# A change to a kernel

A Trainium2 kernel in raw Bass. Each change is traced through the code before it is run; then its result is given, and at the end why.

## The inputs

From the reference program:

~~~python
D_MODEL = 1024
BATCH = 1
SEQ = 512
DEPTH = 2
RMS_EPS = 1e-6
SSD_D_INNER = D_MODEL
SSD_HEAD_DIM = 64
SSD_HEADS = SSD_D_INNER // SSD_HEAD_DIM
SSD_GROUPS = 2
SSD_HEADS_PER_GROUP = SSD_HEADS // SSD_GROUPS
SSD_STATE = 128
SSD_CONV = 4
SSD_CONV_DIM = SSD_D_INNER + 2 * SSD_GROUPS * SSD_STATE
SSD_CHUNK = 128
SSD_NORM_EPS = 1e-5
RET_HEADS = 4
RET_QK_DIM = D_MODEL // 2
RET_V_DIM = D_MODEL
RET_QK_HEAD = RET_QK_DIM // RET_HEADS
RET_V_HEAD = RET_V_DIM // RET_HEADS
RET_CHUNK = 128
ROPE_BASE = 10000.0
IN_WIDTHS = (SSD_D_INNER, SSD_CONV_DIM, SSD_HEADS, RET_QK_DIM, RET_QK_DIM, RET_V_DIM, RET_V_DIM)
IN_PROJ_DIM = SSD_D_INNER + SSD_CONV_DIM + SSD_HEADS + 2 * RET_QK_DIM + 2 * RET_V_DIM
MIX_WIDTH = SSD_D_INNER + RET_V_DIM
RWKV_HEAD = 64
RWKV_HEADS = D_MODEL // RWKV_HEAD
RWKV_DECAY_LORA = 64
RWKV_A_LORA = 64
RWKV_GATE_LORA = 160
RWKV_LN_EPS = 64e-5
MOE_GROUPS = 4
MOE_EXPERTS_PER_GROUP = 4
MOE_EXPERTS = MOE_GROUPS * MOE_EXPERTS_PER_GROUP
~~~

The reference program's inputs, by name, type and shape:

~~~text
x: float32 [1, 512, 1024]
norm_mix_w: float32 [2, 1024]
norm_ffn_w: float32 [2, 1024]
norm_final_w: float32 [1024]
w_in_e: float32 [1, 1024, 5648]
ssd_conv_w: float32 [1, 4, 1536]
ssd_conv_b: float32 [1, 1536]
ssd_dt_bias: float32 [1, 16]
ssd_a_log: float32 [1, 16]
ssd_d: float32 [1, 16]
ssd_norm_w: float32 [1, 1024]
w_out_e: float32 [1, 2048, 1024]
rw_mu: float32 [1, 6, 1024]
rw_wr: float32 [1, 1024, 1024]
rw_wk: float32 [1, 1024, 1024]
rw_wv: float32 [1, 1024, 1024]
rw_wo: float32 [1, 1024, 1024]
rw_w0: float32 [1, 1024]
rw_w1: float32 [1, 1024, 64]
rw_w2: float32 [1, 64, 1024]
rw_a0: float32 [1, 1024]
rw_a1: float32 [1, 1024, 64]
rw_a2: float32 [1, 64, 1024]
rw_g1: float32 [1, 1024, 160]
rw_g2: float32 [1, 160, 1024]
rw_kk: float32 [1, 1024]
rw_ka: float32 [1, 1024]
rw_rk: float32 [1, 16, 64]
rw_lnx_w: float32 [1, 1024]
rw_lnx_b: float32 [1, 1024]
moe_wg: float32 [2, 1024, 4]
moe_bg: float32 [2, 4]
moe_we: float32 [2, 1024, 16]
moe_be: float32 [2, 16]
moe_w1: float32 [2, 16, 1024, 512]
moe_w3: float32 [2, 16, 1024, 512]
moe_w2: float32 [2, 16, 512, 1024]
~~~

## The kernel

This version passes the check below. Parts that the changes do not touch are left out, as marked.

~~~python
from contextlib import ExitStack
import concourse.bass as bass
import numpy as np
from concourse import mybir
ALU = mybir.AluOpType
ACT = mybir.ActivationFunctionType
F32 = mybir.dt.float32
I32 = mybir.dt.int32
U32 = mybir.dt.uint32
AX = mybir.AxisListType
P = 128
SEQ, D = 512, 1024
NT = SEQ // P
KD = D // P
HALF = 512
DEPTH = 2
RMS_EPS = 1e-6
S_HEADS, S_HD, S_GROUPS, S_N, S_CONV = 16, 64, 2, 128, 4
S_HPG = S_HEADS // S_GROUPS
XBC_BLOCKS = (D + 2 * S_GROUPS * S_N) // P
# ... lines 21 to 23 left out
W_HEADS, W_HD, W_LORA, G_LORA = 16, 64, 64, 160
# ... lines 25 to 53 left out
PAIRS = ((("x", 0), ("x", HALF)), (("q", 0), ("k", 0)), (("v", 0), ("v", HALF)), (("z", 0), ("z", HALF)), (("g", 0), ("g", HALF)))
PRODUCTS = ("P1", "P5", "P3", "P2", "P6", "P7", "P4")
HK = KD // 2
# ... lines 57 to 71 left out
    before = (i[:, None] < i[None, :])
    after = (i[:, None] > i[None, :])
# ... lines 74 to 89 left out
    half = R_QK // 2
# ... lines 91 to 118 left out
        self.engine, self.sem, self.n = engine, sem, 0
# ... lines 120 to 128 left out
    def wait(self, n=None):
# ... lines 130 to 157 left out
class Norm:
    def __init__(self, t, tag, w_col, xn, ut, ms, banks, used=(None,) * NT, ffn=False):
        self.t, self.w_col, self.xn, self.ut, self.ms, self.banks, self.used = t, w_col, xn, ut, ms, banks, used
        self.s_ms, self.s_root, self.s_inv = (t.semaphore(f"{tag}_{n}") for n in ("ms", "root", "inverse"))
        self.s_part, self.s_copied = (t.semaphore(f"{tag}_{n}") for n in ("partial_logits", "logits_copied")) if ffn else (None, None)
        self.s_xn, self.s_tr, self.s_ev = (t.semaphore(f"{tag}_{n}") for n in ("xn", "transposed", "evacuated"))
# ... lines 164 to 224 left out
    def evacuate(self, dve, m):
        for b in range(2):
            dve.wait_ge(self.s_tr, 2 * m + b + 1)
            self.t.nc.vector.tensor_tensor(self.ut[:, 4 * b:4 * b + 4, m * P:(m + 1) * P],
                                           self.t.bank[self.banks[m][b]][:, :].rearrange("p (k n) -> p k n", k=4),
                                           wide(self.w_col[:, 4 * b:4 * b + 4].unsqueeze(2), P, 4, P), ALU.mult).then_inc(self.s_ev, 1)
class Combine:
    PAIRS = ((0, 1), (3, 4), (5, 6), (7, 2))
    GATHERED = (0, 2, 6, 10)
    ADDED = (6, 10, 14, 16)
    def __init__(self, t, layer, rows):
        self.t, self.rows = t, rows
        sem = lambda n: t.semaphore(f"combine{layer}_{n}")
# ... lines 238 to 240 left out
    def bind(self, room, pos, n_all, turned, y, y2):
        flat = room.rearrange("p k n -> p (k n)")
        take = lambda at, n: flat[:, at:at + n]
        pairs = lambda at: take(at, 2 * NT).rearrange("p (m j) -> p m j", m=NT)
        self.spread = take(0, NT * 4 * 64).rearrange("p (m s r) -> p m s r", m=NT, s=4)
# ... lines 246 to 275 left out
        ch.add(nc.vector.scalar_tensor_tensor(out=self.rel[0], in0=self.gone, scalar=float(FAR), in1=self.pos[:, :, :], op0=ALU.mult, op1=ALU.add))
# ... lines 277 to 325 left out
        for half in range(2):
# ... lines 327 to 345 left out
        self.rows = Combine(t, layer, rows)
# ... lines 347 to 349 left out
        for half in range(2):
# ... lines 351 to 365 left out
class FirstNorm:
# ... lines 367 to 374 left out
    def sync(self, sp):
# ... lines 376 to 379 left out
        for what in self.LOADS:
# ... lines 381 to 388 left out
            else:
                slot = int(what[1])
                kh, c0 = ((0, 2 * HALF), (1, 2 * HALF), (0, 0), (0, HALF))[slot]
# ... lines 392 to 421 left out
def in_proj_phase(t, a, xn, xs, ut, s2, s3, s4, parts, xbc, xc, z, g, v, q, k, dt, bt, qr, kr, qt, kt, kd, tmp, a_dt, cum, ecum, ea):
# ... lines 423 to 425 left out
    early, late = slice(0, HALF // 2), slice(HALF // 2, SEQ)
# ... lines 427 to 431 left out
        for i, (prod, half) in enumerate((prod, half) for prod in PRODUCTS for half in range(2)):
# ... lines 433 to 445 left out
    made = {s: i + 1 for i, s in enumerate(s for s in steps if s[0] != "cum")}
    copied = {s: i + 1 for i, s in enumerate(s for s in steps if s[0] not in ("first", "cum") and s[2] not in ("P2", "P3", "P7"))}
    summed = {s: i + 1 for i, s in enumerate(("sum", p, c, half) for p in range(len(PAIRS)) for c in ("11", "12", "22") for half in range(2))}
# ... lines 449 to 460 left out
    order = list(range(KD, XBC_BLOCKS)) + list(range(KD))
    def result(p, c, half):
        i, j = int(c[0]) - 1, int(c[1]) - 1
        kind, c0 = PAIRS[p][j]
# ... lines 465 to 471 left out
    def banks(p):
        return [(t.bank[6 * (p % 2) + half], t.bank[2 + half], t.bank[4 + half]) for half in range(2)]
    with ExitStack() as c:
        s_parts = t.semaphore("in_dt_parts")
        s_pe = t.semaphore("in_group")
        s_ev = t.semaphore("in_evacuated")
        s_add = t.semaphore("in_sums_added")
# ... lines 479 to 481 left out
        s_dve = t.semaphore("in_dve")
# ... lines 483 to 488 left out
        s_sum = t.semaphore("in_sum")
# ... lines 490 to 493 left out
        def _(sp):
            begin.sync(sp)
            def load(p, part):
                i, j = int(part[0]) - 1, int(part[1]) - 1
                kind, c0 = PAIRS[p][j]
                slot = place[p][part]
# ... lines 500 to 522 left out
        def _(pe):
# ... lines 524 to 566 left out
            def product(p, prod, half):
                a_bank, c_bank, b_bank = banks(p)[half]
                bank = {"P5": c_bank, "P3": c_bank, "P2": b_bank}.get(prod, a_bank)
                begins = prod in ("P1", "P5", "P2")
                u, w = left[prod], slots[place[p][right[prod]]]
                for b in range(2 if p == 0 else 1):
                    for kk in range(HK):
                        if p == 0:
                            n0 = (2 * half + b) * P
                            mm = nc.tensor.matmul(bank[:, b * SEQ // 2:(b + 1) * SEQ // 2], w[:, kk, n0:n0 + P], u[:, kk, :],
                                                  start=begins and b == 0 and kk == 0, stop=b == 1 and kk == HK - 1, skip_group_check=not begins)
                        else:
                            mm = nc.tensor.matmul(bank[:, :], u[:, kk, half * P:(half + 1) * P], w[:, kk, :],
                                                  start=begins and kk == 0, stop=kk == HK - 1, skip_group_check=not begins)
                return mm
# ... lines 582 to 633 left out
        def _(act):
# ... lines 635 to 637 left out
            def gate(p, c, half):
                if PAIRS[p][0][0] in "zg":
                    act.wait_ge(s_add, summed[("sum", p, c, half)])
                    dst = result(p, c, half)
# ... lines 642 to 644 left out
            for step in steps:
# ... lines 646 to 663 left out
                elif kind == "prod":
                    a_bank, c_bank, _ = banks(p)[m]
# ... lines 666 to 676 left out
                    elif prod == "P4":
                        nc.scalar.activation(result(p, "21", m), seen(p, a_bank), ACT.Silu if PAIRS[p][0][0] in "zg" else ACT.Copy).then_inc(s_ev, 1)
# ... lines 679 to 688 left out
                    if p == 1 and prod in PRODUCTS[3:7]:
                        silu(XBC_BLOCKS - KD + 2 * PRODUCTS[3:7].index(prod) + m)
                    if p == 1 and (prod, m) == ("P4", 1):
# ... lines 692 to 694 left out
        def _(pool):
            for p in range(len(PAIRS)):
                part = {n: slots[slot] for n, slot in place[p].items()}
# ... lines 698 to 701 left out
                nc.gpsimd.tensor_tensor(part["12"], part["12"], part["11"], ALU.subtract).then_inc(s_t, 1)
                landed("22")
                pool.wait_ge(s_t, 4 * p + 1)
                pool.wait_ge(s_pe, made[("prod", p, "P3", 1)])
                nc.gpsimd.tensor_tensor(part["22"], part["22"], part["12"], ALU.subtract).then_inc(s_t, 1)
                pool.wait_ge(s_t, 4 * p + 2)
                pool.wait_ge(s_pe, made[("prod", p, "P1", 1)])
                nc.gpsimd.tensor_tensor(part["11"], part["22"], part["11"], ALU.subtract).then_inc(s_t, 1)
# ... lines 710 to 716 stand in the diff
            nc.vector.memset(xbc[:, :, 0:S_CONV - 1], 0.0).then_inc(s_pad, 1)
            begin.vector(dve)
            early_low, early_high, late_low, late_high = left["P1"], left["P2"], left["P5"], left["P4"]
            nc.vector.tensor_tensor(s3, early_low, late_low, ALU.subtract).then_inc(s_left, 1)
            dve.wait_ge(s_left, 1)
            dve.wait_ge(s_pe, made[("bands", 0, None, 0)])
            nc.vector.tensor_tensor(late_low, late_low, late_high, ALU.add).then_inc(s_left, 1)
            dve.wait_ge(s_left, 2)
            nc.vector.tensor_tensor(s2, late_low, early_low, ALU.subtract).then_inc(s_left, 1)
            dve.wait_ge(s_left, 3)
            nc.vector.tensor_tensor(s4, early_high, s2, ALU.subtract).then_inc(s_left, 1)
# ... lines 728 to 739 left out
            def sums(p, c):
                prod, first, column = {"11": ("P2", "P1", 2), "12": ("P6", "P6", 1), "22": ("P7", "P5", 0)}[c]
                for half in range(2):
                    dve.wait_ge(s_pe, made[("prod", p, prod, half)])
                    dve.wait_ge(s_ev, copied[("prod", p, first, half)])
                    dst = result(p, c, half)
                    nc.vector.tensor_tensor(dst, dst, seen(p, banks(p)[half][column]), ALU.add).then_inc(s_add, 1)
            for b in range(KD, XBC_BLOCKS):
                dve.wait_ge(s_ev, copied[("x", 0, None, b - KD)])
# ... lines 749 to 810 left out
def retention_phase(t, qt, kt, kd, v, g, s, state, yraw, y, a_dt, mov):
    nc = t.nc
    gamma = [1.0 - 2.0 ** (-5.0 - h) for h in range(R_HEADS)]
    with ExitStack() as c:
# ... lines 815 to 878 left out
        def _(pool):
            upto = wide(t.common[:, C_UPTO:C_UPTO + P].unsqueeze(1), P, S_HPG, P)
            for u in range(MOV):
                c0 = u * S_HPG
# ... lines 883 to 923 left out
class RetentionEnd:
    def __init__(self, t, yr, g, scratch):
        self.t, self.yr, self.g, self.scratch = t, yr, g, scratch
        self.s_ms, self.s_root, self.s_inv, self.s_done = (t.semaphore(f"ret_end_{n}") for n in ("ms", "root", "inverse", "done"))
# ... lines 928 to 940 left out
        both = self.t.ret_ss[:, NT - 1, :]
        self.t.nc.scalar.activation(both, both, ACT.Sqrt, bias=self.t.eps[:, 0:1]).then_inc(self.s_root, 1)
    def inverse(self, dve):
        dve.wait_ge(self.s_root, 1)
        both = self.t.ret_ss[:, NT - 2:NT, :]
# ... lines 946 to 959 left out
class OutProjection:
    ORDER = [("P1", 0), ("P1", 1), ("P2", 0)] + [(prod, half) for prod in ("P5", "P3") for half in range(2)] + [("P2", 1)] + [
        (prod, half) for prod in ("P6", "P7", "P4") for half in range(2)]
# ... lines 963 to 966 left out
    def __init__(self, t, c, a, y, yr, mt, early_sums, late_sums, first):
        self.t, self.y, self.yr, self.mt, self.first = t, y, yr, mt, first
        self.w = a["w_out_e"][0].rearrange("(j k p) n -> j p k n", p=P, k=KD)
        sem = lambda n: t.semaphore(f"wout_{n}")
        self.s_yr, self.s_yr_ev, self.s_scaled, self.s_tr, self.s_ev = sem("yr_turned"), sem("yr_kept"), sem("ssd_scaled"), sem("turned"), sem("kept")
        self.s_pe, self.s_add, self.s_t, self.s_left = sem("product"), sem("added"), sem("weight_sums"), sem("token_sums")
        self.norm = ffn_norm(t, c, 0, [(2 * (m % 2), 2 * (m % 2) + 1) for m in range(NT)], (None, None, 0, 1))
        self.slots = [t.ring[i // 2][:, i % 2 * HK:(i % 2 + 1) * HK, :] for i in range(4)]
        self.made = {(p, prod, half): i + 1 for i, (p, prod, half) in enumerate(
            (p, prod, half) for p in range(self.SOURCES) for prod, half in (self.ORDER if p == 0 else self.LAST))}
# ... lines 977 to 985 left out
        early, late = slice(0, HALF // 2), slice(HALF // 2, SEQ)
# ... lines 987 to 991 left out
    def load(self, sp, p, part):
        i, j = int(part[0]) - 1, int(part[1]) - 1
        slot = self.place[p][part]
# ... lines 995 to 1027 left out
    def banks(self, p, half):
        return self.t.bank[6 * p + half], self.t.bank[2 + half], self.t.bank[4 + half]
    def product(self, pe, p, prod, half, waits):
        t, nc = self.t, self.t.nc
        a_bank, c_bank, b_bank = self.banks(p, half)
        bank = {"P5": c_bank, "P3": c_bank, "P2": b_bank}.get(prod, a_bank)
        begins = prod in ("P1", "P5", "P2")
        part = self.right[prod]
        if (p, prod) == (0, "P2"):
            waits["y"](pe)
        if (p, prod) == (0, "P5"):
            waits["scores"](pe)
        if prod in ("P1", "P3", "P2"):
            pe.wait_ge(t.s_wout[self.place[p][part]], self.loaded[(p, part)])
        if prod in ("P5", "P6", "P7", "P4"):
            pe.wait_ge(self.s_t, 4 * p + {"P5": 1, "P6": 2, "P7": 3, "P4": 4}[prod])
        if prod in ("P5", "P3"):
            pe.wait_ge(self.s_left, 4 * p + (2 if prod == "P5" else 4))
        if p and prod in ("P5", "P2"):
            pe.wait_ge(self.s_add, self.added[(0, "P3" if prod == "P5" else "P2", half)])
        if p and prod == "P1":
            pe.wait_ge(self.s_ev, KD)
        if prod in ("P3", "P6", "P7", "P4"):
            pe.wait_ge(self.s_add, self.added[(p, {"P3": "P5", "P6": "P1", "P7": "P6", "P4": "P7"}[prod], half)])
        u, w = self.left[p][prod], self.slots[self.place[p][part]]
        for kk in range(HK):
            mm = nc.tensor.matmul(bank[:, :], u[:, kk, half * P:(half + 1) * P], w[:, kk, :],
                                  start=begins and kk == 0, stop=kk == HK - 1, skip_group_check=not begins)
        mm.then_inc(self.s_pe, 1)
# ... lines 1057 to 1059 left out
        for i, (prod, half) in enumerate(self.ORDER):
# ... lines 1061 to 1071 left out
        for prod, half in self.LAST:
# ... lines 1073 to 1102 left out
        owner.tensor_tensor(left["P7"], early_low, late_low, ALU.subtract).then_inc(self.s_left, 1)
# ... lines 1104 to 1106 left out
        owner.tensor_tensor(left["P6"], late_low, early_low, ALU.subtract).then_inc(self.s_left, 1)
        engine.wait_ge(self.s_left, 4 * p + 3)
        owner.tensor_tensor(left["P3"], early_high, left["P6"], ALU.subtract).then_inc(self.s_left, 1)
# ... lines 1110 to 1130 left out
    def add(self, dve, p, prod, half):
        a_bank, c_bank, b_bank = self.banks(p, half)
        bank = {"P5": c_bank, "P3": c_bank, "P2": b_bank}.get(prod, a_bank)
        i, j = (int(n) - 1 for n in self.GOES_TO[prod])
        dve.wait_ge(self.s_pe, self.made[(p, prod, half)])
        before = {"P2": (p, "P1", half), "P6": (p, "P3", half), "P7": (p, "P5", half)}.get(prod)
# ... lines 1137 to 1151 left out
        for prod, half in self.ORDER:
# ... lines 1153 to 1156 left out
        for prod, half in self.LAST:
# ... lines 1158 to 1171 left out
def ssd_phase(t, xc, xs, bt, z, dt, a_dt, mov, ecum, e, xdt, xde, state, decayed, y1, cbm, y, yr, g, ending):
# ... lines 1173 to 1176 left out
    with ExitStack() as c:
# ... lines 1178 to 1189 left out
        s_dve = t.semaphore("ssd_dve")
# ... lines 1191 to 1276 left out
        def _(pool):
            ch = Chain(pool, s_pool)
            for u, (m, gr) in enumerate(steps):
                c0 = m * S_HEADS + gr * S_HPG
# ... lines 1281 to 1298 left out
        def _(dve):
            ch = Chain(dve, s_dve)
            def tail(u):
                m, gr = steps[u]
                c0 = m * S_HEADS + gr * S_HPG
# ... lines 1304 to 1363 left out
def moe(t, a, layer, first, ending):
# ... lines 1365 to 1377 left out
    ut, bank = A["ut"], t.bank
# ... lines 1379 to 1381 left out
    with ExitStack() as c:
        sem = lambda n: t.semaphore(f"moe{layer}_{n}")
# ... lines 1384 to 1403 left out
        oh_g = sb("group", [P, NT, GROUPS])
# ... lines 1405 to 1409 left out
        prod, over = (sb(n, [P, NT, EXPERTS]) for n in ("prod", "over"))
# ... lines 1411 to 1433 left out
        after = ending(t, c)
# ... lines 1435 to 1439 left out
        before, ones = t.common[:, C_BEFORE:C_BEFORE + P], t.common[:, C_ONES:C_ONES + P]
# ... lines 1441 to 1448 left out
        def _(sp):
# ... lines 1450 to 1455 left out
            last = last_visit(sp)
# ... lines 1457 to 1485 left out
        def _(pe):
# ... lines 1487 to 1523 left out
            last = last_visit(pe)
            def hidden(i, first=False):
                if not first:
                    pe.wait_ge(s_xte, STEPS * i + len(FIRST))
                for j in range(4):
# ... lines 1529 to 1536 left out
                    for s in range(2):
                        for k in (2 * j, 2 * j + 1):
                            half, kk = divmod(k, KD // 2)
# ... lines 1540 to 1546 left out
                    for k in (2 * j, 2 * j + 1):
                        half, kk = divmod(k, KD // 2)
# ... lines 1549 to 1616 left out
        def _(act):
# ... lines 1618 to 1621 left out
            last = last_visit(act)
# ... lines 1623 to 1653 left out
        def _(dve):
# ... lines 1655 to 1715 left out
            def begins(first, last):
# ... lines 1717 to 1763 left out
            def picked(pair):
                half, kk = divmod(2 * pair, KD // 2)
# ... lines 1766 to 1832 left out
            last = last_visit(dve)
# ... lines 1834 to 1872 left out
        def _(pool):
# ... lines 1874 to 1892 left out
            last = last_visit(pool)
            with pool.Fori(0, last - 1) as i:
# ... lines 1895 to 1901 left out
            pool.wait_ge(s_st, STORES * 16 * last + STORES * 16)
            pool.wait_ge(s_h, STEPS * last + STEPS)
            pool.sem_inc(s_free, 1)
            ending_rows.gathers(pool)
            pool.wait_ge(s_xa, 32 * last)
            pool.wait_ge(s_xb, 16 * last)
            for loaded in s_w13 + s_w2:
# ... lines 1909 to 1915 stand in the diff
    MID = P // 2 - 1
    BANKS, SUM, BONUS = 5, 6, 7
    DIAG = (5, 6)
    EXPS = 2 * NT + 1
    low, top = slice(0, W_LORA), slice(W_LORA, P)
# ... lines 1921 to 1927 stand in the diff
        s_lora, s_gate = sem("lora_loaded"), sem("gate_loaded")
        s_scaled, s_tanh = sem("mix_scaled"), sem("tanh")
        s_xj, s_pe, s_ev, s_one, s_dve = sem("mix"), sem("group"), sem("evacuated"), sem("one_minus_mu"), sem("proj_dve")
        s_sq, s_sum, s_max, s_root, s_inv = (sem(n) for n in ("key_squares", "key_sums", "key_floored", "key_roots", "key_inverse"))
        s_d, s_p, s_k2, s_bon, s_out, s_pool, s_ends, s_rk = (sem(n) for n in (
            "decay_sums", "decay_exps", "decayed_by_dve", "bonus", "decayed_by_pool", "pool", "ends", "rk"))
        s_rp, s_rev, s_radd, s_rt, s_rs = (sem(n) for n in ("r_product", "r_evacuated", "r_added", "r_weight_sums", "r_token_sums"))
        early, late = slice(0, SEQ // 2), slice(SEQ // 2, SEQ)
        token = [sigma[:, 2 * i:2 * i + 2, :].rearrange("p a (c n) -> p (a c) n", n=SEQ // 2) for i in range(3)]
        left = {"P1": xj[0][:, 0:HK, early], "P2": xj[0][:, HK:KD, early], "P3": token[2], "P4": xj[0][:, HK:KD, late],
                "P5": xj[0][:, 0:HK, late], "P6": token[0], "P7": token[1]}
        part = {f"{i + 1}{j + 1}": t.ring[j][:, i * HK:(i + 1) * HK, :] for i in range(2) for j in range(2)}
        right = {"P1": "11", "P5": "12", "P3": "22", "P2": "21", "P6": "22", "P7": "11", "P4": "21"}
        order = [(prod, half) for prod in ("P1", "P2", "P5", "P3", "P6", "P7", "P4") for half in range(2)]
        made = {step: i + 1 for i, step in enumerate(order)}
        copied = {step: i + 1 for i, step in enumerate((prod, half) for prod in ("P1", "P5", "P6", "P4") for half in range(2))}
# ... lines 1944 to 1949 stand in the diff
            return r[:, b:b + 2, i * SEQ // 2:(i + 1) * SEQ // 2]
        def seen(bank):
            return bank[:, :].rearrange("p (b n) -> p b n", b=2)
        first = Diagonal(t, "rw", u)
# ... lines 1954 to 1957 left out
        def _(sp):
            def half_of(name, half, slot):
                sp.dma_start(t.ring[slot][:, :, :], a[name][0].rearrange("(k p) n -> p k n", p=P)[:, :, half * HALF:(half + 1) * HALF]
                             ).then_inc(s_w[slot], 16)
# ... lines 1962 to 1964 left out
            sp.wait_ge(s_rp, made[("P6", 1)])
            half_of("rw_wk", 0, 1)
            sp.wait_ge(s_rp, made[("P4", 1)])
            half_of("rw_wk", 1, 0)
# ... lines 1969 to 1986 stand in the diff
                pe.wait_ge(s_sq, b + 1)
                if b >= 2:
                    pe.wait_ge(s_max, b - 1)
                nc.tensor.matmul(t.bank[SUM - b % 2][:, :], t.common[:, C_SAME:C_SAME + P], sq[b % 2], start=True, stop=True).then_inc(s_sum, 1)
            def bonus(b):
                pe.wait_ge(s_rk, b + 1)
                for m in range(NT):
                    mm = nc.tensor.matmul(t.bank[BONUS][:, m * W_HEADS + 2 * b:m * W_HEADS + 2 * b + 2], tmp["x"][:, b % 3, m * P:(m + 1) * P],
                                          t.common[:, C_HALF:C_HALF + 2], start=True, stop=True)
                mm.then_inc(s_bon, 1)
            for half in range(2):
                pe.wait_ge(t.s_wr[half], 16)
            def product(prod, half):
                a_bank, c_bank, b_bank = banks[half]
                bank = {"P5": c_bank, "P3": c_bank, "P2": b_bank}.get(prod, a_bank)
                begins = prod in ("P1", "P5", "P2")
                if prod in ("P5", "P3"):
                    pe.wait_ge(s_rs, 2 if prod == "P5" else 4)
                if prod in ("P5", "P6", "P7", "P4"):
                    pe.wait_ge(s_rt, {"P5": 1, "P6": 2, "P7": 3, "P4": 4}[prod])
                if prod in ("P3", "P6", "P7"):
                    pe.wait_ge(s_rev, copied[({"P3": "P5", "P6": "P1", "P7": "P6"}[prod], half)])
                if prod == "P4":
                    pe.wait_ge(s_radd, summed[("22", half)])
                for b in range(2):
                    n0 = (2 * half + b) * P
                    for kk in range(HK):
                        if half == 0 and b == 0 and prod in ("P1", "P2"):
                            pe.wait_ge(s_xj, (HK if prod == "P2" else 0) + kk + 1)
                        mm = nc.tensor.matmul(bank[:, b * SEQ // 2:(b + 1) * SEQ // 2], part[right[prod]][:, kk, n0:n0 + P], left[prod][:, kk, :],
                                              start=begins and b == 0 and kk == 0, stop=b == 1 and kk == HK - 1, skip_group_check=not begins)
                mm.then_inc(s_rp, 1)
            for prod, half in order:
                product(prod, half)
                if (prod, half) == ("P3", 1):
                    pe.wait_ge(s_lora, 16)
                    for k_ in range(KD):
                        pe.wait_ge(s_xj, KD + 2 * k_ + 2)
                        nc.tensor.matmul(t.bank[DOWN_BANK][low, :], down[:, k_, low], xj[1][:, k_, :], start=k_ == 0, stop=k_ == KD - 1)
                        mm = nc.tensor.matmul(t.bank[DOWN_BANK][top, :], down[:, k_, top], k[:, k_, :], start=k_ == 0, stop=k_ == KD - 1)
                    mm.then_inc(s_pe, 1)
            pe.wait_ge(s_rev, len(copied))
            pe.wait_ge(s_radd, len(summed))
            pe.wait_ge(s_tanh, 1)
            pe.wait_ge(s_ev, DOWN + 1)
            for b in range(KD):
                for j, rows in enumerate((low, top)):
                    group(UP + 2 * b + j, P, [(up[rows, b * P:(b + 1) * P], lora[rows, :])])
            pe.wait_ge(s_xj, KD * 4)
            pe.wait_ge(s_gate, 16)
            group(G1, P, [(gate_down[:, k_, 0:P], xj[1][:, k_, :]) for k_ in range(KD)])
            pe.wait_ge(s_ev, G1 + 2 - BANKS)
            for k_ in range(KD):
                for m in range(NT):
                    mm = nc.tensor.matmul(t.bank[(G1 + 1) % BANKS][m * GB:(m + 1) * GB, m * P:(m + 1) * P], gate_down[:, k_, P:P + GB],
                                          xj[1][:, k_, m * P:(m + 1) * P], start=k_ == 0, stop=k_ == KD - 1)
            mm.then_inc(s_pe, 1)
            pe.wait_ge(s_xj, KD * 5)
            for b in range(KD):
                slot = 1 - b // 4
                if b % 4 == 0:
                    pe.wait_ge(s_w[slot], 16)
                group(K0_ + b, P, [(t.ring[slot][:, k_, (b % 4) * P:(b % 4 + 1) * P], xj[0][:, k_, :]) for k_ in range(KD)],
                      between=b - 1 if b else None)
# ... lines 2051 to 2075 stand in the diff
                    rows = slice(m * GB, (m + 1) * GB)
                    nc.tensor.matmul(t.bank[i % BANKS][:, :], sg[rows, 1, m * P:(m + 1) * P], gate_up[rows, D + o:D + o + HALF],
                                     start=False, stop=True).then_inc(s_pe, 1)
        @block.scalar
        def _(act):
            def evacuate(i, dst, func, rows=P, bias=0.0):
                act.wait_ge(s_pe, i + 1)
                kw = {} if func is ACT.Copy else {"bias": bias}
                nc.scalar.activation(dst, t.bank[i % BANKS][0:rows, :], func, **kw).then_inc(s_ev, 1)
            def key_root(b):
                act.wait_ge(s_max, b + 1)
# ... lines 2087 to 2089 left out
            def decays(b):
# ... lines 2091 to 2094 left out
                for m in range(NT):
                    at = slice(b * NT + m, b * NT + m + 1)
                    nc.scalar.activation(pinv[:, m, :], sigma[:, b, m * P:(m + 1) * P], ACT.Exp, bias=keep["up"][:, at], scale=-LOG_DECAY).then_inc(s_p, 1)
                for m in range(NT):
                    at = slice(b * NT + m, b * NT + m + 1)
                    nc.scalar.activation(pt[:, m, 1:], sigma[:, b, m * P:(m + 1) * P], ACT.Exp, bias=keep["down"][:, at], scale=LOG_DECAY).then_inc(s_p, 1)
# ... lines 2101 to 2107 left out
            def keep_result(prod, c_, half):
                a_bank, c_bank, _ = banks[half]
# ... lines 2110 to 2114 left out
            act.wait_ge(s_pe, DOWN + 1)
            nc.scalar.activation(lora[low, :], t.bank[DOWN_BANK][low, :], ACT.Tanh).then_inc(s_tanh, 1)
            nc.scalar.activation(lora[top, :], t.bank[DOWN_BANK][top, :], ACT.Copy).then_inc(s_ev, 1)
            for prod, c_ in (("P6", "12"), ("P4", "21")):
                for half in range(2):
                    keep_result(prod, c_, half)
            for b in range(KD):
                for j, (dst, bias) in enumerate(((sigma, "w0"), (ag, "a0"))):
                    evacuate(UP + 2 * b + j, dst[:, b, :], ACT.Sigmoid, bias=t.col(bias)[:, b:b + 1])
            evacuate(G1, sg[:, 0, :], ACT.Sigmoid)
            act.wait_ge(s_pe, G1 + 2)
            for m in range(NT):
                band = slice(m * GB, (m + 1) * GB)
                ins = nc.scalar.activation(sg[band, 1, m * P:(m + 1) * P], t.bank[(G1 + 1) % BANKS][band, m * P:(m + 1) * P], ACT.Sigmoid)
            ins.then_inc(s_ev, 1)
            for b in range(KD):
                col = SHIFT_V * KD + b
                nc.scalar.activation(xj[1][:, b, :], ut[:, b, :], ACT.Copy, scale=keep["one_minus_mu"][:, col:col + 1]).then_inc(s_scaled, 1)
            for b in range(KD):
                evacuate(K0_ + b, k[:, b, :], ACT.Copy)
                act.wait_ge(s_ev, K0_ + b + 1)
                if b >= 2:
                    act.wait_ge(s_sum, b - 1)
                nc.scalar.activation(sq[b % 2], k[:, b, :], ACT.Square, scale=t.col("kk")[:, b:b + 1]).then_inc(s_sq, 1)
# ... lines 2139 to 2142 left out
                    key_root(b - 1)
                    decays(b - 1)
            key_root(KD - 1)
            decays(KD - 1)
# ... lines 2147 to 2157 stand in the diff
        @block.vector
        def _(dve):
            ch = Chain(dve, s_dve)
            one = keep["one_minus_mu"]
# ... lines 2162 to 2173 left out
            for first_mix, last_mix in ((0, 1), (1, 3)):
# ... lines 2175 to 2179 left out
                if first_mix == 0:
                    dve.wait_ge(s_xj, KD)
                    early_low, early_high, late_low, late_high = left["P1"], left["P2"], left["P5"], left["P4"]
                    nc.vector.tensor_tensor(left["P7"], early_low, late_low, ALU.subtract).then_inc(s_rs, 1)
# ... lines 2184 to 2186 left out
                    nc.vector.tensor_tensor(left["P6"], late_low, early_low, ALU.subtract).then_inc(s_rs, 1)
                    dve.wait_ge(s_rs, 3)
                    nc.vector.tensor_tensor(left["P3"], early_high, left["P6"], ALU.subtract).then_inc(s_rs, 1)
            for c_, last, held, column in (("11", "P2", "P1", 2), ("12", "P6", "P6", 1), ("22", "P7", "P5", 0)):
                for half in range(2):
                    dve.wait_ge(s_rp, made[(last, half)])
                    dve.wait_ge(s_rev, copied[(held, half)])
                    dst = result(c_, half)
# ... lines 2195 to 2210 left out
            dve.wait_ge(s_pe, DOWN + 1)
            mix(xj[1], SHIFT_G)
            dve.wait_ge(s_rp, made[("P4", 1)])
            mix(xj[0], SHIFT_K)
            sums()
            dve.wait_ge(s_pe, G1 + 2)
            for b in range(KD):
                dve.wait_ge(s_scaled, 3 * KD + b + 1)
                shifted(xj[1], SHIFT_V, b)
            def key_inverse(b):
                dve.wait_ge(s_sum, b + 1)
                nc.vector.tensor_scalar(root, t.bank[SUM - b % 2][:, :], 1e-24, None, ALU.max).then_inc(s_max, 1)
                dve.wait_ge(s_root, 2 * b + 2)
                nc.vector.scalar_tensor_tensor(out=kkn[:, b, :], in0=k[:, b, :], scalar=t.col("kk")[:, b:b + 1], in1=root,
                                               op0=ALU.mult, op1=ALU.mult).then_inc(s_inv, 1)
                dve.wait_ge(s_inv, b + 1)
            def products(b):
# ... lines 2228 to 2232 left out
                ch.link(nc.vector.tensor_scalar(k2, ag[:, b, :], 1.0, t.col("ka")[:, b:b + 1], ALU.subtract, ALU.mult))
                ch.link(nc.vector.scalar_tensor_tensor(out=k2, in0=k2, scalar=1.0, in1=k[:, b, :], op0=ALU.add, op1=ALU.mult))
                nc.vector.scalar_tensor_tensor(out=x, in0=r[:, b, :], scalar=t.col("rk")[:, b:b + 1], in1=k2, op0=ALU.mult,
                                               op1=ALU.mult).then_inc(s_rk, 1)
                dve.wait_ge(s_p, EXPS * (b + 1))
# ... lines 2238 to 2246 stand in the diff
            nc.vector.tensor_copy(keep["bonus"], t.bank[BONUS][:, 0:NT * W_HEADS])
            dve.wait_ge(s_k2, 2 * KD)
            dve.wait_ge(s_out, 2 * KD)
# ... lines 2250 to 2255 stand in the diff
            ch = Chain(pool, s_pool)
            for half in range(2):
                pool.wait_ge(t.s_wr[half], 16)
            pool.wait_ge(s_xj, KD)
            nc.gpsimd.tensor_tensor(part["12"], part["12"], part["11"], ALU.subtract).then_inc(s_rt, 1)
            pool.wait_ge(s_rt, 1)
            pool.wait_ge(s_rp, made[("P3", 1)])
            nc.gpsimd.tensor_tensor(part["22"], part["22"], part["12"], ALU.subtract).then_inc(s_rt, 1)
            pool.wait_ge(s_rt, 2)
            nc.gpsimd.tensor_tensor(part["11"], part["22"], part["11"], ALU.subtract).then_inc(s_rt, 1)
            nc.gpsimd.tensor_tensor(part["21"], part["21"], part["22"], ALU.subtract).then_inc(s_rt, 1)
            for b in range(KD):
                pt, pinv = tmp["pt"][:, b % 2, :, 1:], tmp["pinv"][:, b % 2].rearrange("p m n -> p (m n)")
                by_chunk = r[:, b, :].rearrange("p (m n) -> p m n", m=NT)
                pool.wait_ge(s_p, EXPS * (b + 1))
                pool.wait_ge(s_rk, b + 1)
# ... lines 2272 to 2277 stand in the diff
        self.t, self.u = t, u
        self.s_product, self.s_evacuated = t.semaphore(f"{tag}_diagonal"), t.semaphore(f"{tag}_diagonal_evacuated")
        self.s_step, self.s_solved = t.semaphore(f"{tag}_elimination"), t.semaphore(f"{tag}_solved")
        self.turned, self.solved = (u[n].rearrange("p (c n) -> p c n", c=B32) for n in ("turned", "solved"))
    def product(self, sigma, ag, batch, banks, n):
        t = self.t
        m2, b = divmod(n, KD)
        for i in range(P // B32):
            cols = slice((2 * batch + m2) * P + i * B32, (2 * batch + m2) * P + (i + 1) * B32)
            for rr in range(2):
                rows = slice(64 * rr, 64 * rr + 64)
                mm = t.nc.tensor.matmul(t.bank[banks[rr]][i * B32:(i + 1) * B32, n * B32:(n + 1) * B32], sigma[rows, b, cols], ag[rows, b, cols],
                                        start=True, stop=True)
        if n == 2 * KD - 1:
            mm.then_inc(self.s_product, 1)
    def evacuate(self, act, banks):
        act.wait_ge(self.s_product, 1)
        for rr in range(2):
            self.t.nc.scalar.activation(self.u["diag"][:, rr * HALF:(rr + 1) * HALF], self.t.bank[banks[rr]][:, :], ACT.Copy).then_inc(self.s_evacuated, 1)
# ... lines 2297 to 2314 left out
class HeadNorm:
# ... lines 2316 to 2321 left out
        self.order = {}
# ... lines 2323 to 2351 left out
    def bonus(self, m):
        self.dve.wait_ge(self.s_bv, self.begun(m) + 1)
        self.ch.link(self.t.nc.vector.tensor_tensor(self.y[:, m, :], self.y[:, m, :], self.v[:, m, :], ALU.add))
    def gate(self, m):
        self.t.nc.vector.tensor_tensor(self.y[:, m, :], self.y[:, m, :], self.g[:, m, :], ALU.mult).then_inc(self.s_y, 1)
    def squares(self, pool, m):
# ... lines 2358 to 2362 left out
        bonus = self.keep["bonus"][:, m * W_HEADS:(m + 1) * W_HEADS]
        nc.gpsimd.tensor_tensor(self.heads(self.v[:, m, :]), self.heads(self.v[:, m, :]), self.per_head(bonus), ALU.mult).then_inc(self.s_bv, 1)
def rwkv_scan_phase(t, a, sigma, ag, r, k, v, g, btok, ktok, u, state, keep, wo_ring, s_w):
# ... lines 2366 to 2370 left out
    DIAG = (1, 2)
# ... lines 2372 to 2379 left out
    half = lambda rr: slice(64 * rr, 64 * rr + 64)
    quarter = lambda i: slice(B * i, B * i + B)
    with ExitStack() as c:
        sem = lambda n: t.semaphore(f"scan_{n}")
# ... lines 2384 to 2390 left out
        s_up, s_up_e, s_y, s_y_e, s_st = (sem(n) for n in ("update", "update_added", "y", "y_evacuated", "state"))
# ... lines 2392 to 2572 left out
        def _(act):
            def rows_evacuation(first, end):
                for n in range(first, end):
                    _, dst, m, j = todo[n]
# ... lines 2577 to 2627 left out
        def _(dve):
# ... lines 2629 to 2655 left out
            early, middle, late = {}, {}, {}
# ... lines 2657 to 2714 left out
def rwkv_out_phase(t, a, y, v, g, lnw, lnb, sq, mt, ring, s_w, keep, first):
    nc = t.nc
    LAST = NT - 1
    with ExitStack() as c:
        sem = lambda n: t.semaphore(f"out_{n}")
        s_tr, s_ev, s_pe, s_add = sem("transposed"), sem("evacuated"), sem("product"), sem("added")
# ... lines 2721 to 2770 left out
        def _(act):
            def evacuate(m):
                for i in range(2):
                    act.wait_ge(s_tr, 2 * m + i + 1)
                    nc.scalar.activation(mt[:, 4 * i:4 * i + 4, m * P:(m + 1) * P],
                                         t.bank[2 * (m % 2) + i][:, :].rearrange("p (k n) -> p k n", k=4), ACT.Copy).then_inc(s_ev, 1)
# ... lines 2777 to 2814 left out
def rwkv(t, a):
# ... lines 2816 to 2841 left out
    s_w = [t.semaphore(f"wo_loaded{i}") for i in range(2)]
    wo_ring = [t.ring[1], M["ag"]]
    rwkv_scan_phase(t, a, M["sigma"], M["ag"], M["r"], M["k"], V["v"], V["g"], btok, ktok, u, state, keep, wo_ring, s_w)
    first = FirstExpert(t, a, 1)
    rwkv_out_phase(t, a, btok, V["v"], V["g"], u["lnw"], u["lnb"], u["sq"], M["r"], wo_ring, s_w, keep, first)
    return first
class CombinedFinal:
    def __init__(self, t, c, a, out, w, rows, y):
        sem = lambda n: t.semaphore(f"final_{n}")
        self.t, self.out, self.w, self.y, self.final_w = t, out, w, y, a["final_w"]
        self.s_w, self.s_ms, self.s_root, self.s_inv, self.s_y, self.s_out = (sem(n) for n in ("weight", "ms", "root", "inverse", "y", "out"))
        self.ms = c.enter_context(t.nc.sbuf_tensor("final_ms", [P, NT], F32))
        self.rows = Combine(t, DEPTH - 1, rows)
# ... lines 2855 to 2900 left out
def trunk(nc, a, out):
    with ExitStack() as c:
# ... lines 2903 to 2905 left out
        t.cols, t.rows = sb("cols", [P, N_COLS]), sb("rows", [P, N_ROWS])
        t.common, t.l0c = sb("common", [P, C_ALL]), sb("layer0", [P, L0_ALL])
        t.zero = sb("zero", [P, D])
# ... lines 2909 to 2914 left out
        t.weight, t.slot, t.meta = sb("weight", [P, NT, 2]), sb("slot", [P, NT, 2], U32), sb("meta", [1, 1 + 2 * TABLE], I32)
        t.index = sb("index", [P, STEPS], U32)
        t.arena = sb("arena", [P, ARENA])
        t.bank = [c.enter_context(nc.psum_tensor(f"bank{i}", [P, HALF], F32)) for i in range(8)]
# ... lines 2919 to 2930 left out
        ring = views(t, 0, [("r0", (KD, HALF)), ("r1", (KD, HALF))])
        t.ring = [ring["r0"], ring["r1"]]
# ... lines 2933 to 2968 left out
        first = FirstExpert(t, a, 0)
# ... lines 2970 to 2976 left out
        first = rwkv(t, a)
        F = views(t, 0, [("y", (NT, D)), ("free", (NT, D)), ("rows", (2 * NT, D))])
        moe(t, a, 1, first, lambda t, c: CombinedFinal(t, c, a, out, t.zero, F["rows"], F["y"]))
def kernel(**inputs):
# ... lines 2981 to 3004 left out
    first = np.concatenate([f["rw_w1"][0], f["rw_a1"][0]], 1)
# ... lines 3006 to 3008 left out
    arrays["rw_g2"] = np.concatenate([f["rw_g2"][0][:P], np.tile(f["rw_g2"][0][P:], (P // (G_LORA - P), 1))], 1)
# ... lines 3010 to 3020 left out
~~~

## The check

Each version is built for the chip and then run in the instruction-level simulator with its race detector on. The run must end, and the outputs must be finite and agree with the reference within bounds. A version can fail by a data race, a semaphore race, a deadlock, NaN or inf, wrong values, a read of memory that it has not written, or a refusal by the build. The simulator fills memory that was never written with NaN and refuses most reads of bytes that still belong to an earlier tile. The race detector takes semaphore waits and drains, with what follows from them, as order. Queue order serves between TensorE's matmuls and transposes, except in the row-tile case below; on another engine it does not order a compute instruction's write after an earlier compute instruction's read, whatever the distance. It also counts as data races, when nothing orders them, two engines on one PSUM bank and 32-partition quadrant, reads included; two matmuls from different row tiles of one tiling mode into one bank and quadrant; and two Pool instructions in which different Q7 cores both read or both write the same 16 partitions, the cores being counted from each operand's start partition. A wait on an engine's compute instruction covers its earlier compute instructions. Most reads of SBUF or PSUM bytes last written under another tensor's name are refused, padding included.

## Change 1, to the kernel above

~~~diff
--- before.py
+++ after.py
@@ -710,7 +710,6 @@
                 landed("21")
                 pool.wait_ge(s_pe, made[("prod", p, "P2", 1)])
                 nc.gpsimd.tensor_tensor(part["21"], part["21"], part["22"], ALU.subtract).then_inc(s_t, 1)
-            nc.gpsimd.memset(t.zero[:, :], 0.0)
         @block.vector
         def _(dve):
             ch = Chain(dve, s_dve)
@@ -1909,7 +1908,7 @@
                 pool.wait_ge(loaded, 32 * last + 32)
 def rwkv_proj_phase(t, a, ut, xj, sg, lora, weights, sigma, ag, r, k, v, g, kkn, sq, root, tmp, keep, u):
     nc = t.nc
-    DOWN, UP, G1, K0_, V0_, G2 = 0, 1, 17, 19, 27, 35
+    DOWN, UP, G1, K0_, G2 = 0, 1, 17, 19, 27
     SHIFT_R, SHIFT_W, SHIFT_A, SHIFT_G, SHIFT_K, SHIFT_V = 0, 1, 4, 5, 2, 3
     starting = ((SHIFT_R, xj[0]), (SHIFT_W, xj[1]), (SHIFT_A, k))
     GB = G_LORA - P
@@ -1921,7 +1920,7 @@
     down = weights[:, 0:KD * P].rearrange("p (k n) -> p k n", k=KD)
     up = weights[:, KD * P:KD * P + D]
     gate_down = weights[:, KD * P + D:].rearrange("p (k n) -> p k n", k=KD)
-    gate_up = t.ring[1].rearrange("p k n -> p (k n)")[:, 0:2 * D]
+    gate_up = t.ring[0].rearrange("p k n -> p (k n)")[:, HK * HALF:HK * HALF + 2 * D]
     with ExitStack() as c:
         sem = lambda n: t.semaphore(f"rw_{n}")
         s_w = [sem(f"weights{i}") for i in range(2)]
@@ -1944,6 +1943,14 @@
         summed = {step: i + 1 for i, step in enumerate((c_, half) for c_ in ("11", "12", "22") for half in range(2))}
         banks = [(t.bank[half], t.bank[2 + half], t.bank[4 + half]) for half in range(2)]
         DOWN_BANK = SUM
+        s_vp, s_vev, s_vadd, s_vt, s_vs = (sem(n) for n in ("v_product", "v_evacuated", "v_added", "v_weight_sums", "v_token_sums"))
+        v_part = {f"{i + 1}{j + 1}": t.ring[1 - j][:, i * HK:(i + 1) * HK, :] for i in range(2) for j in range(2)}
+        v_right = {"P1": "11", "P5": "12", "P3": "22", "P2": "21", "P6": "12", "P7": "11", "P4": "21"}
+        v_left = {"P1": xj[1][:, 0:HK, early], "P2": xj[1][:, HK:KD, early], "P3": xj[1][:, HK:KD, early], "P4": xj[1][:, HK:KD, late],
+                  "P5": xj[1][:, 0:HK, late], "P6": xj[1][:, 0:HK, early], "P7": t.zero.rearrange("p (k n) -> p k n", k=HK)}
+        def v_result(c_, half):
+            i, j = int(c_[0]) - 1, int(c_[1]) - 1
+            return v[:, 2 * i + half, j * HALF:(j + 1) * HALF]
         def result(c_, half):
             i, j = int(c_[0]) - 1, int(c_[1]) - 1
             b = 4 * j + 2 * half
@@ -1969,18 +1976,17 @@
             for half in range(2):
                 sp.wait_ge(s_pe, K0_ + 4 * half + 4)
                 half_of("rw_wv", half, 1 - half)
-            sp.wait_ge(s_pe, V0_ + 4)
-            sp.dma_start(gate_up, a["rw_g2"]).then_inc(s_w[1], 16)
+            sp.wait_ge(s_vp, made[("P3", 1)])
+            sp.wait_ge(s_vt, 2)
+            sp.dma_start(gate_up, a["rw_g2"]).then_inc(s_w[0], 16)
         @block.tensor
         def _(pe):
-            def group(i, rows, pairs, between=None, spread=None):
+            def group(i, rows, pairs, between=None):
                 if i >= BANKS:
                     pe.wait_ge(s_ev, i - BANKS + 1)
                 for n, (left, right) in enumerate(pairs):
                     if n == 4 and between is not None:
                         key_sums(between)
-                    if spread is not None:
-                        first.product(sigma, ag, 0, DIAG, spread + n)
                     mm = nc.tensor.matmul(t.bank[i % BANKS][0:rows, :], left, right, start=n == 0, stop=n == len(pairs) - 1)
                 mm.then_inc(s_pe, 1)
             def key_sums(b):
@@ -2051,25 +2057,53 @@
                 if b >= 3:
                     bonus(b - 3)
             pe.wait_ge(s_xj, KD * 6)
-            for n in range(2 * NT):
-                half, m = divmod(n, NT)
-                slot = 1 - half
-                if m == 0:
-                    pe.wait_ge(s_w[slot], 32)
-                group(V0_ + n, P, [(xj[1][:, k_, m * P:(m + 1) * P], t.ring[slot][:, k_, :]) for k_ in range(KD)],
-                      between=KD - 1 if n == 0 else None, spread=(n - 3) * KD if n in (3, 4) else None)
-                if n in (0, 2, 3):
-                    bonus(KD - 3 + (0, None, 1, 2)[n])
-                if n == 2:
+            def v_product(prod, half):
+                a_bank, c_bank, b_bank = banks[half]
+                bank = {"P5": c_bank, "P3": c_bank, "P2": b_bank}.get(prod, a_bank)
+                begins = prod in ("P1", "P5", "P2")
+                if prod == "P1":
+                    pe.wait_ge(s_ev, G2 - 1 + half)
+                    pe.wait_ge(s_w[1], 32)
+                if prod == "P2" and half:
+                    pe.wait_ge(s_max, KD)
+                if prod == "P5":
+                    pe.wait_ge(s_vt, 1)
+                if prod in ("P5", "P6", "P3"):
+                    pe.wait_ge(s_vs, {"P5": 2, "P6": 3, "P3": 4}[prod])
+                if prod == "P3" and half == 0:
+                    pe.wait_ge(s_vadd, summed[("11", 1)])
                     pe.wait_ge(s_max, KD)
                     pe.wait_ge(s_k2, 2 * KD)
                     pe.wait_ge(s_out, 2 * KD)
-            pe.wait_ge(s_w[1], 48)
+                if prod in ("P6", "P7", "P4"):
+                    pe.wait_ge(s_vt, {"P6": 2, "P7": 3, "P4": 4}[prod])
+                if prod in ("P3", "P6", "P7"):
+                    pe.wait_ge(s_vev, copied[({"P3": "P5", "P6": "P1", "P7": "P6"}[prod], half)])
+                if prod == "P4":
+                    pe.wait_ge(s_vadd, summed[("22", half)])
+                for kk in range(HK):
+                    if prod == "P1" and half == 0 and kk == 2:
+                        key_sums(KD - 1)
+                    if prod == "P3":
+                        for n in range(2):
+                            first.product(sigma, ag, 0, DIAG, 2 * (half * HK + kk) + n)
+                    mm = nc.tensor.matmul(bank[:, :], v_left[prod][:, kk, half * P:(half + 1) * P], v_part[v_right[prod]][:, kk, :],
+                                          start=begins and kk == 0, stop=kk == HK - 1, skip_group_check=not begins)
+                mm.then_inc(s_vp, 1)
+            for prod, half in order:
+                v_product(prod, half)
+                if (prod, half) in (("P1", 0), ("P1", 1), ("P2", 1)):
+                    bonus(KD - 3 + (("P1", 0), ("P1", 1), ("P2", 1)).index((prod, half)))
+            pe.wait_ge(s_vev, copied[("P6", 1)])
+            pe.wait_ge(s_vadd, len(summed))
+            pe.wait_ge(s_w[0], 48)
             for half in range(2):
                 o = half * HALF
                 for m in range(NT):
                     i = G2 + half * NT + m
                     pe.wait_ge(s_ev, i - BANKS + 1)
+                    if i - G2 < BANKS and i % BANKS < 2:
+                        pe.wait_ge(s_vev, copied[("P4", i % BANKS)])
                     nc.tensor.matmul(t.bank[i % BANKS][:, :], sg[:, 0, m * P:(m + 1) * P], gate_up[:, o:o + HALF], start=True, stop=False)
                 for m in range(NT):
                     i = G2 + half * NT + m
@@ -2147,11 +2181,17 @@
             act.wait_ge(s_p, EXPS * KD)
             for name in ("mid", "end"):
                 nc.scalar.activation(keep[name], keep[name], ACT.Exp, scale=LOG_DECAY).then_inc(s_ends, 1)
-            for n in range(2 * NT):
-                half, m = divmod(n, NT)
-                if n == NT:
-                    first.evacuate(act, DIAG)
-                evacuate(V0_ + n, v[:, m, half * HALF:(half + 1) * HALF], ACT.Copy)
+            def keep_v(prod, c_, half):
+                a_bank, c_bank, _ = banks[half]
+                act.wait_ge(s_vp, made[(prod, half)])
+                nc.scalar.activation(v_result(c_, half), (c_bank if prod == "P5" else a_bank)[:, :], ACT.Copy).then_inc(s_vev, 1)
+            for prod, c_ in (("P1", "11"), ("P5", "22")):
+                for half in range(2):
+                    keep_v(prod, c_, half)
+            first.evacuate(act, DIAG)
+            for prod, c_ in (("P6", "12"), ("P4", "21")):
+                for half in range(2):
+                    keep_v(prod, c_, half)
             for half in range(2):
                 for m in range(NT):
                     evacuate(G2 + half * NT + m, g[:, m, half * HALF:(half + 1) * HALF], ACT.Copy)
@@ -2238,9 +2278,30 @@
                 nc.vector.tensor_tensor(by_chunk(k[:, b, :]), by_chunk(k2), pinv, ALU.mult).then_inc(s_k2, 1)
                 nc.vector.scalar_tensor_tensor(out=by_chunk(sigma[:, b, :]), in0=by_chunk(kkn[:, b, :]), scalar=-1.0, in1=pt[:, :, 0:P], op0=ALU.mult,
                                                op1=ALU.mult).then_inc(s_k2, 1)
+            v_early_low, v_early_high, v_late_low, v_late_high = v_left["P1"], v_left["P2"], v_left["P5"], v_left["P4"]
             for b in range(KD):
                 key_inverse(b)
                 products(b)
+                if b == 3:
+                    nc.vector.tensor_tensor(v_left["P7"], v_early_low, v_late_low, ALU.subtract).then_inc(s_vs, 1)
+                if b == 4:
+                    dve.wait_ge(s_vs, 1)
+                    nc.vector.tensor_tensor(v_late_low, v_late_low, v_late_high, ALU.add).then_inc(s_vs, 1)
+            def v_sum(c_, half):
+                last, held, column = {"11": ("P2", "P1", 2), "12": ("P6", "P6", 1), "22": ("P7", "P5", 0)}[c_]
+                dve.wait_ge(s_vp, made[(last, half)])
+                dve.wait_ge(s_vev, copied[(held, half)])
+                dst = v_result(c_, half)
+                nc.vector.tensor_tensor(dst, dst, banks[half][column][:, :], ALU.add).then_inc(s_vadd, 1)
+            dve.wait_ge(s_w[0], 32)
+            nc.vector.tensor_tensor(v_part["12"], v_part["12"], v_part["11"], ALU.subtract).then_inc(s_vt, 1)
+            dve.wait_ge(s_vp, made[("P1", 1)])
+            dve.wait_ge(s_vs, 2)
+            nc.vector.tensor_tensor(v_early_low, v_late_low, v_early_low, ALU.subtract).then_inc(s_vs, 1)
+            v_sum("11", 0)
+            v_sum("11", 1)
+            dve.wait_ge(s_vs, 3)
+            nc.vector.tensor_tensor(v_early_high, v_early_high, v_early_low, ALU.subtract).then_inc(s_vs, 1)
             dve.wait_ge(s_ends, 2)
             nc.vector.tensor_tensor(keep["factor"][:, :, 0:NT - 1], keep["end"][:, :, 0:NT - 1], keep["mid"][:, :, 1:NT], ALU.mult)
             dve.wait_ge(s_bon, KD)
@@ -2250,6 +2311,10 @@
             first.begin(dve)
             for c0 in range(B32 - 1):
                 first.eliminate(c0)
+                if c0 in (4, 9):
+                    v_sum("12", c0 // 9)
+                if c0 in (13, 17):
+                    v_sum("22", c0 // 17)
             first.finish(0)
         @block.gpsimd
         def _(pool):
@@ -2272,6 +2337,13 @@
                 nc.gpsimd.tensor_tensor(by_chunk, by_chunk, pt, ALU.mult).then_inc(s_out, 1)
                 ch.link(nc.gpsimd.tensor_tensor(ag[:, b, :], ag[:, b, :], kkn[:, b, :], ALU.mult))
                 nc.gpsimd.tensor_tensor(ag[:, b, :], ag[:, b, :], pinv, ALU.mult).then_inc(s_out, 1)
+            pool.wait_ge(s_vp, made[("P5", 1)])
+            nc.gpsimd.tensor_tensor(v_part["12"], v_part["22"], v_part["12"], ALU.subtract).then_inc(s_vt, 1)
+            pool.wait_ge(s_vt, 2)
+            nc.gpsimd.tensor_tensor(v_part["11"], v_part["12"], v_part["11"], ALU.subtract).then_inc(s_vt, 1)
+            nc.gpsimd.tensor_tensor(v_part["21"], v_part["21"], v_part["12"], ALU.subtract).then_inc(s_vt, 1)
+            pool.wait_ge(s_vp, made[("P7", 1)])
+            nc.gpsimd.memset(t.zero[:, :], 0.0)
 B32 = 32
 class Diagonal:
     def __init__(self, t, tag, u):
~~~

### Trace

1. Hunks in order.
 - In_proj: the Pool `memset(t.zero)` goes.
 - Constants: `V0_` is dropped, so G2 falls from 35 to 27.
 - `gate_up` moves from ring[1] columns 0:2048 to ring[0] columns 2048:4096.
 - Five semaphores (`s_vp, s_vev, s_vadd, s_vt, s_vs`), the `v_part`/`v_left` maps and `v_result` are added.
 - SP: the gate load waits on `s_vp` and `s_vt` and counts on `s_w[0]`.
 - PE: eight V groups become 14 products over banks 0-5, with DIAG in banks 5 and 6.
 - ACT: `keep_v` replaces the V evacuations.
 - DVE: S3, S1, T1, S2, S4 and six `v_sum`.
 - Pool: T2, T3, T4 and a `t.zero` memset.

2. Algebra. T1 = B12−B11 is put in "12". Pool then makes "12" = B22−T1 = T2, "11" = T2−B11 = B22−B12 = T3, and "21" = B21−T2. S3 = A11−A21 goes to `t.zero`, S1 = A21+A22 to late_low, S2 = S1−A11 to early_low, S4 = A12−S2 to early_high. Result 11 is P1+P2. Bank a after P6 holds P1+P6, and adding bank c (P5+P3) gives 12. Bank a after P7, plus P5, gives 22. P4 then makes 21. Signs and `v_right` (P6 uses "12", which is T2 here) agree. `v_result` uses tile 2i+half and column half j; `v_part` uses `ring[1 - j]`, matching `half_of("rw_wv", half, 1 - half)`. Values come out right.

3. Numbers. made: P1 1,2; P2 3,4; P5 5,6; P3 7,8; P6 9,10; P7 11,12; P4 13,14. copied: P1 1,2; P5 3,4; P6 5,6; P4 7,8. summed: 11→1,2; 12→3,4; 22→5,6. ACT's `keep_v` order and DVE's `v_sum` order follow these (c0 = 4, 9, 13, 17 give halves 0, 1, 0, 1).

4. T1 on DVE waits only `s_w[0]` ≥ 32 but also reads "11" in ring[1]. Could that load still be in flight? The Trainium skill's DMA page says completion is not FIFO per issuing engine, so the trace does not rest on the SP order. DVE has, however, passed `key_inverse(7)`, which waits `s_sum` ≥ 8. That increment is `key_sums(KD - 1)`, issued at P1 half 0, kk 2, after `pe.wait_ge(s_w[1], 32)`. The chain orders the load.

5. PE reads ring[0] ("12", "22") with no wait at 32 of its own. P5 waits `s_vt` ≥ 1, raised by T1 after DVE's `s_w[0]` wait; P3 follows P5. Pool reads "22" after `s_vp` ≥ 6. Covered.

6. In-place weight writes. T2 overwrites "12" after P5 half 1. T3 overwrites "11" after P1, and T4 "21" after P2, both earlier than P5 on the queue. T3 and T4 wait `s_vt` ≥ 2. The gate load covers 2048 elements, exactly "22"; its readers are P3 (`s_vp` ≥ 8) and T2 (`s_vt` ≥ 2), both awaited. Its increment to 48 comes after the waits at 32, and PE waits 48.

7. Token sums. S3 reads xj[1], written by DVE's own `shifted`; same-engine reads need a wait. By b = 3 `dve.wait_ge(s_inv, b + 1)` has covered those older instructions. S1 waits `s_vs` 1 before overwriting late_low. S2 overwrites early_low after `s_vp` ≥ 2 and `s_vs` 2. S4 overwrites early_high after `v_sum("11", 1)` waited `s_vp` ≥ 4, and after `s_vs` 3. P5, P6 and P3 wait 2, 3, 4; P7's S3 is count 1, already implied. PE's `s_xj` ≥ 48 precedes P1.

8. Banks at entry. Groups 25 and 26 used banks 0 and 1; P1 waits `s_ev` ≥ 26 and 27. Groups 22, 23, 24 (banks 2, 3, 4) are earlier counts. Bank 5 held key sums 7; P2 half 1 waits `s_max` ≥ 8. Inside: P3 waits P5's copy, P6 waits P1's, P7 waits P6's, P4 waits `s_vadd` 5 or 6. Bank c is read for "12" after P6, hence after P3.

9. DIAG. The first `first.product` write to bank 5 follows `s_vadd` ≥ 2, so DVE has read P2 half 1; bank 6 follows `s_max` ≥ 8. Index `2 * (half * HK + kk) + n` runs 0, 1, ... 15, so `s_product` fires at 15. sigma and ag are final by `s_k2` and `s_out` ≥ 16. The two row halves go to different banks.

10. Banks at exit. i = 27, 28, 29 use banks 2, 3, 4: sums awaited by `s_vadd` ≥ 6. i = 30, 31 use banks 0, 1 and wait `s_vev` 7 and 8. `s_pe` stands at 27 after the K groups, so evacuate(27) waits 28. Counts match.

11. Deadlock? PE in P1 half 0 issues key sums 7, needing only ACT's eighth square. Bonuses 5, 6, 7 need `s_rk` 6, 7, 8, and P2 half 1 needs `s_max` 8; DVE gets there on key sums 7 alone. P5 needs T1, which DVE issues next. P3 half 0 needs S4, which needs P2 and ACT's P1 copies. P4 needs DVE's c0 = 13 and 17, which need P7 only. ACT's DIAG evacuation sits after P5's copies and before P6's, as PE issues them. No cycle among the printed waits.

12. `t.zero`: [128,1024] splits into (4,256), the shape of a token quarter. Its first read here is P7, after S3. The new memset waits `s_vp` ≥ 12, so no read is outstanding. Does an earlier phase need the zeros removed from in_proj? The printed lines show no read before this phase; the one later use printed hands it to `CombinedFinal` as `w`. The deciding lines are left out, so nothing is charged, but a hidden layer-0 read of those zeros would no longer find them. Whether five more semaphores fit cannot be counted from the printed lines.

13. `v` is now written at tiles 2 and 3 after P5, before the `s_out` wait. An alias with Pool's last operands would matter; the views are left out.

14. Forecast: a pass. The riskiest new access is T1's read of ring[1], closed by `pe.wait_ge(s_w[1], 32)` ahead of `key_sums(KD - 1)`. What remains is an unseen early use of `t.zero`.

Verdict before the run: it passes the check (chance of passing: 72 in 100).

### Result

The version passed the check. It also gave the right result on a Trainium2 chip.

## Why change 1 passed

A near version failed with a data race:

~~~text
PsumBankConflict: PSUM bank conflict (core 0): Activation READ(bank1) and the earlier PE WRITE(bank1) both use PSUM bank 1, partitions 0-31, and nothing orders them: the earlier instruction is PE instruction #2857 and engine Activation is only synchronized with PE instructions through #2848.
Prior Instruction I-5116 :  PE Matmult wait:S[rw_evacuated]>=27 out=[dt.float32@bank1_set:[[512, 128], [1, 512]]] in=[dt.float32@arena_set+2560:[[44800, 128], [1, 512]], dt.float32@arena_set+40960:[[44800, 128], [1, 128]]] start_tensor_calc=True stop_tensor_calc=False tile_size=(128, 128) tile_position=(0, 0) 
[cut]
~~~

From that version to this one:

~~~diff
--- before.py
+++ after.py
@@ -2103,5 +2103,5 @@
                     i = G2 + half * NT + m
                     pe.wait_ge(s_ev, i - BANKS + 1)
-                    if half == 0 and i % BANKS < 2:
+                    if i - G2 < BANKS and i % BANKS < 2:
                         pe.wait_ge(s_vev, copied[("P4", i % BANKS)])
                     nc.tensor.matmul(t.bank[i % BANKS][:, :], sg[:, 0, m * P:(m + 1) * P], gate_up[:, o:o + HALF], start=True, stop=False)
~~~

The weakest point is where the gate groups reuse the V product's banks. With `G2` at 27, `i` runs 27 to 34 over banks 2, 3, 4, 0, 1, 2, 3, 4. ACT may still be copying banks 0 and 1 for P4 as those groups begin.

The old guard, `pe.wait_ge(s_ev, i - BANKS + 1)`, asks 27 for `i` = 31, and the K evacuations already supply that. P4's copies count on `s_vev`. The line that holds is `if i - G2 < BANKS and i % BANKS < 2:`. It selects `i` = 30 and 31, which wait for `s_vev` 7 and 8.

The near version tested `half == 0`. Its first half stops at `i` = 30, so `i` = 31 in the second half wrote bank 1 unguarded. The message shows it: PE Matmult #2857, `wait:S[rw_evacuated]>=27`, `out` bank 1. The Activation read is likely P4's second copy, ordered only through PE #2848.

The deciding rule stands in the check and in the Trainium skill's PSUM page: two engines on one PSUM bank and 32-partition quadrant need an order, reads included. On the chip such an overlap raises an error. The near version on a chip: not run. Banks 2 to 4 are covered by `pe.wait_ge(s_vadd, len(summed))`.

The trace in hindsight. Step 10 decided it: it lists banks 2, 3, 4 and then 0, 1, and finds `s_vev` 7 and 8 at `i` = 30 and 31. The closing step named T1's read instead as the riskiest access.

Step 11 is false three times. "needing only ACT's eighth square": `key_sums(KD - 1)` also waits for `s_max` ≥ 6. "DVE gets there on key sums 7 alone": `s_max` 8 comes after `products(6)`, which waits for `s_p` ≥ 63. "which need P7 only": `v_sum("22", half)` also waits for P5's copies, `s_vev` ≥ 3 or 4, and stands on DVE's queue behind the "12" sums; P7's own wait for P6's copies already covers those copies. None makes a cycle.

Steps 12 and 13 left the earlier use of `t.zero`, the semaphore total and the placing of `v` to lines left out. The passing run and build settle all three for this program.

To carry over. When a group numbering over rotating PSUM banks is shortened and a differently counted block takes the same banks before it, list the bank of each of the first `BANKS` groups and check that the wait covers that block's last reader, across the loop's half boundary too.
